# A change to a kernel

A Trainium2 kernel in raw Bass. Each change is traced through the code before it is run; then its result is given, and at the end why.

## The inputs

From the reference program:

~~~python
D_MODEL = 1024
BATCH = 1
SEQ = 256
DEPTH = 1
CHUNK = 64
CONV_CH = D_MODEL
CONV_K = 31
D_INNER = 2 * D_MODEL
HEAD_DIM = 64
N_HEADS = D_INNER // HEAD_DIM
N_GROUPS = 8
HEADS_PER_GROUP = N_HEADS // N_GROUPS
D_STATE = 128
SSM_CONV_K = 4
XBC_CH = D_INNER + 2 * N_GROUPS * D_STATE
FFN_HIDDEN = ((8 * D_MODEL // 3 + 255) // 256) * 256
RMS_EPS = 1e-6
LN_EPS = 1e-5
OFF_Z = 2 * CONV_CH
OFF_XBC = OFF_Z + D_INNER
OFF_DT = OFF_XBC + XBC_CH
OFF_GATE = OFF_DT + N_HEADS
IN_COLS = OFF_GATE + 2 * D_MODEL
LRU_HEADS = 16
LRU_HEAD_DIM = 64
D_LRU = LRU_HEADS * LRU_HEAD_DIM
SC_GROUPS = 8
SC_GROUP_DIM = 64
D_SC = SC_GROUPS * SC_GROUP_DIM
D_MIX = D_LRU + D_SC
D_IN = 2 * D_LRU + 3 * D_SC
LRU_CONV_WIDTH = 4
SC_CONV_WIDTH = 3
RG_C = 8.0
D_FF = 3 * D_MODEL
FFN_CONV_WIDTH = 3
EPS = 1e-6
_drawn_inputs = setup_inputs
def setup_inputs(seed=0):
    out = dict(first_inputs(seed))
    for name, value in second_inputs(seed + 1).items():
        if name != "x":
            out[name + "_2"] = value
    return out
def setup_inputs(seed=0):
    import zlib
    import numpy as np
    out = dict(_drawn_inputs(seed))
    spreads = {}
    factors = {'gate_b': 8.0,
     'glu_b': 4.783,
     'conv_ln_b': 5.726,
     'conv_pw_b': 3.452,
     'ssm_conv_b': 2.689,
     'norm1_g_2': 5.926,
     'lru_conv_b_2': 27.568,
     'lru_ba_2': 64.0,
     'lru_bx_2': 64.0,
     'norm2_g_2': 46.376,
     'final_g_2': 7.493}
    for name, (base, spread) in spreads.items():
        noise = np.random.default_rng([zlib.crc32(name.encode()), seed]).standard_normal(out[name].shape)
        drawn = base * np.exp(spread * noise) if base else spread * noise
        out[name] = jnp.asarray(drawn.astype(out[name].dtype))
    for name, factor in factors.items():
        out[name] = (out[name] * factor).astype(out[name].dtype)
    return out
~~~

## The kernel

This version passes the check below. Parts that the changes do not touch are left out, as marked.

~~~python
from contextlib import ExitStack
import numpy as np
import concourse.bass as bass
from concourse import mybir
F32 = mybir.dt.float32
F32R = mybir.dt.float32r
ALU = mybir.AluOpType
ACT = mybir.ActivationFunctionType
P = 128
T = 256
D = 1024
KD = D // P
TT = T // P
PIECE = 8 * P
RING = 8
# ... lines 16 to 18 left out
PAD = CONV_K - 1
# ... lines 20 to 25 left out
FFN = 2816
KF = FFN // P
D_LRU = 1024
D_SC = 512
KSC = D_SC // P
LRU_K = 4
SC_K = 3
# ... lines 33 to 35 left out
RMS_EPS = 1e-6
# ... lines 37 to 52 left out
LRUX0 = DOWN1 + KF
SC0 = LRUX0 + KD
LRUG0 = SC0 + 3 * KSC
# ... lines 56 to 98 left out
def split_order(p, turn=0):
    return sum(q not in NATIVE for q in range(p)) + 1 + (6 if p < GATES0 else 8) * turn
STAGED_FFN1 = KD
class Count:
    def __init__(self, sem):
        self.sem, self.n, self.turn = sem, 0, None
    def value(self):
        return self.n if self.turn is None else self.n + self.per * self.turn
    def up(self, instruction):
        instruction.then_inc(self.sem, 1)
        self.n += 1
        return self.value()
# ... lines 111 to 115 left out
def hybrid_kernel(nc, x_in, weights, params_in, w_dt, lru_w, consts, out):
    cs_dram = nc.dram_tensor("cs_dram", [HEADS + HPG, T], F32).ap()
    stack = ExitStack()
    with stack:
        def sb(name, shape, dt=F32, scope=stack):
            return scope.enter_context(nc.sbuf_tensor(name, shape, dt))
        def sem(name):
            return stack.enter_context(nc.semaphore(name))
# ... lines 124 to 127 left out
        h_hi = sb("h_hi", [P, KD, T], F32R)
        h_lo = sb("h_lo", [P, KD, T], F32R)
# ... lines 130 to 132 left out
        zero = sb("zero", [P, P], F32R)
        mean = sb("mean", [P, T])
        sq_sum = sb("sq_sum", [P, 2, T])
        moment = sb("moment", [P, TT])
        scale = sb("scale", [P, TT])
        stage = sb("stage", [P, 2, T])
        stage2 = sb("stage2", [P, 2, T])
        sp = sb("sp", [P, 8, KD])
        ident = cst[:, 0:P]
        ones = cst[:, P:2 * P]
# ... lines 143 to 149 left out
        sq_wide = sb("sq_wide", [P, KD, PAD + T])
# ... lines 151 to 158 left out
        xdt = sb("xdt", [P, TT, HPG, HD], scope=s3)
# ... lines 160 to 175 left out
        ig = sb("ig", [P, KD, T], scope=s5)
        a_t = sb("a_t", [P, KD, T], scope=s5)
        th = sb("th", [P, KD, T], scope=s5)
        bd = sb("bd", [P, KD, 2, P], scope=s5)
        sc = sb("sc", [P, KSC, T], scope=s5)
        lru = sb("lru", [P, KD, T], scope=s5)
        sc_sum = sb("sc_sum", [P, T], scope=s5)
        u2 = sb("u2", [P, 2, LRU_K - 1 + T], scope=s5)
        s5.close()
        xp, rg = sq_wide, m_wide
        def staging(k):
            return (stage if k % 4 < 2 else stage2)[:, k % 2, :]
        rs, rs2 = mean[:, :], sq_sum[:, 1, :]
        A = [stack.enter_context(nc.psum_tensor(f"A{i}", [P, 512], F32)) for i in range(4)]
# ... lines 190 to 196 stand in the diff
            return DOWN1 + 2 * KD + (DOWN1_REST * (m | 1) + DOWN1_REST - 1) // 8 + 1
        def out2_done(m):
            return OUT2 + KSC + (m | 1) + 1
        def splits_before(m, done, first, end):
# ... lines 201 to 210 stand in the diff
        hi_ready, lo_ready, pieces_done = sem("hi_ready"), sem("lo_ready"), sem("pieces_done")
        constants_written = sem("constants_written")
        squares_ready, sums_ready, squares_summed = sem("squares_ready"), sem("sums_ready"), sem("squares_summed")
        mean_ready, scale_ready, rstd_ready = sem("mean_ready"), sem("scale_ready"), sem("rstd_ready")
        staged, stage_hi, operand_ready = sem("staged"), sem("stage_hi"), sem("operand_ready")
        act_steps, dve_steps, pool_steps = sem("act_steps"), sem("dve_steps"), sem("pool_steps")
        dt_raw_ready, dt_raw_used, cs_ready, tok_psum, scale_read = (
            sem("dt_raw_ready"), sem("dt_raw_used"), sem("cs_ready"), sem("tok_psum"), sem("scale_read"))
        gates_ready, rs_ready, rs2_ready, scaled = sem("gates_ready"), sem("rs_ready"), sem("rs2_ready"), sem("scaled")
        dt_abs, dt_exp = sem("dt_abs"), sem("dt_exp")
        cs_stored, csrow_loaded = sem("cs_stored"), sem("csrow_loaded")
        gate_ready, pairs_drained, drained = sem("gate_ready"), sem("pairs_drained"), sem("drained")
        conv_ready, silu_ready = sem("conv_ready"), sem("silu_ready")
        cb_ready, cb_used, xt_ready, xdt_ready = sem("cb_ready"), sem("cb_used"), sem("xt_ready"), sem("xdt_ready")
        dec_ready, m_ready, y_ready, yz_ready = sem("dec_ready"), sem("m_ready"), sem("y_ready"), sem("yz_ready")
        ysq_ready, first_tap = sem("ysq_ready"), sem("first_tap")
        conv_operand_ready, mixed_ready = sem("conv_operand_ready"), sem("mixed_ready")
        m_copied = sem("m_copied")
        conv_sum_ready, centred, conv_norm, mix_drained = (
            sem("conv_sum_ready"), sem("centred"), sem("conv_norm"), sem("mix_drained"))
        x_new, lru_w_loaded, c_ready, sp_exp = sem("x_new"), sem("lru_w_loaded"), sem("c_ready"), sem("sp_exp")
        copied, xp_ready, bd_ready, bd_drained, a_ready, m2_ready, mult_ready, gelu_ready = (
            sem("copied"), sem("xp_ready"), sem("bd_ready"), sem("bd_drained"), sem("a_ready"), sem("m2_ready"),
# ... lines 234 to 239 stand in the diff
        def dcol(name, c):
            return par[:, bass.ds(c + AT[name], 1)]
        block = stack.enter_context(nc.Block())
        @block.sync
        def _(sp_):
            for half_x in range(2):
                ks = slice(half_x * KD // 2, (half_x + 1) * KD // 2)
                sp_.dma_start(x[:, ks, :], x_in[:, ks, :]).then_inc(x_loaded[half_x], 16)
            sp_.dma_start(par[:, :], params_in).then_inc(const_loaded, 16)
            sp_.dma_start(cst[:, :], consts).then_inc(const_loaded, 16)
            for p, src in enumerate(stream_order()):
                s = p % RING
                if p >= RING:
                    if p - RING in NATIVE:
                        sp_.wait_ge(pieces_done, p - RING + 1)
                    else:
                        sp_.wait_ge(lo_ready, split_order(p - RING))
# ... lines 257 to 264 left out
        def _(pool):
            nc.gpsimd.memset(half[:, :], -0.5).then_inc(constants_written, 1)
            nc.gpsimd.memset(zero[:, :].bitcast(F32), 0.0).then_inc(constants_written, 1)
# ... lines 268 to 270 left out
            def rsqrt(n):
                pool.wait_ge(mean_ready, n)
                nc.gpsimd.tensor_tensor(scale[:, :], moment[:, :], half[:, :], ALU.pow).then_inc(scale_ready, 1)
# ... lines 274 to 276 left out
        def _(pe):
            mm = nc.tensor.matmul
            def tile(slot, j, hi, lo, dst, first, last, free=False):
                wh = w_hi[:, slot, j * P:(j + 1) * P]
                wl = w_lo[:, slot, j * P:(j + 1) * P]
                mm(dst, wh, lo, start=first, stop=False, skip_group_check=free)
                mm(dst, wh, hi, start=False, stop=False, skip_group_check=free)
                return mm(dst, wl, hi, start=False, stop=last, skip_group_check=free)
            def native_loaded(p, turn=0):
                pe.wait_ge(loaded[p % RING], 16 * (p // RING + 1) + 16 * turn)
            def native_piece(p, dst, operand, ready=None):
                native_loaded(p)
                for k in range(KD):
                    if ready is not None:
                        pe.wait_ge(ready, k + 1)
                    ins = mm(dst, raw[:, p % RING, k * P:(k + 1) * P], operand[:, k, :], start=k == 0, stop=k == KD - 1)
                ins.then_inc(pieces_done, 1)
            def chunk_piece(p, turn, dst, hi, lo, operand=None):
                pe.wait_ge(lo_ready, split_order(p, turn))
                for k in range(KD):
                    if operand is not None:
                        pe.wait_ge(operand_ready, operand + k + 1)
                    ins = tile(p % RING, k, hi[:, k, :], lo[:, k, :], dst, k == 0, k == KD - 1)
                ins.then_inc(pieces_done, 1)
            def clear_accumulators():
                for b in range(4):
                    mm(B[:, b, :], zero[:, :], zero[:, :].unsqueeze(1).to_broadcast([P, 4, P]), start=True,
                       stop=False, skip_group_check=True)
            def first_two(p, operand):
                pe.wait_ge(lo_ready, split_order(p + 1))
                for k in range(KD):
                    pe.wait_ge(operand_ready, operand + k + 1)
                    for j in range(2):
# ... lines 310 to 322 stand in the diff
                stay_clocked(bank, 3)
                spread_scale(norm_n, norm_bank)
                stay_clocked(bank, after)
            def scaled_four(p, operand, summed_n, norm_n, banks, norm_bank):
                pe.wait_ge(lo_ready, split_order(p + 3))
                for k in range(KD):
                    pe.wait_ge(operand_ready, operand + k + 1)
                    for j in range(4):
                        ins = tile((p + j) % RING, k, h_hi[:, k, :], h_lo[:, k, :], banks[j], k == 0, k == KD - 1)
                        if k == KD - 1:
                            ins.then_inc(pieces_done, 1)
                chunk_piece(p + 4, 0, banks[4], h_hi, h_lo)
                summed_squares(summed_n, norm_bank)
                pe.wait_ge(lo_ready, split_order(p + 5))
                for k in range(KD):
# ... lines 338 to 361 stand in the diff
                for t in range(TT):
                    ins = mm(bank[:, t:t + 1], sq_sum[:, 0, t * P:(t + 1) * P], ones[:, 0:1], start=True, stop=True)
                ins.then_inc(sums_ready, 1)
            def spread_scale(n, bank=A[3]):
                pe.wait_ge(scale_ready, n)
                for t in range(TT):
                    ins = mm(bank[:, T + t * P:T + (t + 1) * P], scale[:, t:t + 1].to_broadcast([P, P]), ident, start=True,
                             stop=True)
                ins.then_inc(rstd_ready, 1)
            def stay_clocked(bank, n):
                for _ in range(n):
                    mm(bank, zero[:, :], zero[:, :].unsqueeze(1).to_broadcast([P, 4, P]), start=True, stop=True,
                       skip_group_check=True)
            pe.wait_ge(constants_written, 4)
            stay_clocked(A[2][:, :], 14)
            pe.wait_ge(const_loaded, 32)
            summed_squares(1)
            stay_clocked(A[2][:, :], 1)
            spread_scale(1)
            def first_native(p):
                native_loaded(p)
                native_loaded(p + 1)
                for k in range(KD):
                    pe.wait_ge(staged, k + 1)
                    for j in range(2):
                        ins = mm(A[j][:, 0:T], raw[:, p + j, k * P:(k + 1) * P], hf[:, k, :], start=k == 0,
                                 stop=k == KD - 1)
                        if k == KD - 1:
                            ins.then_inc(pieces_done, 1)
            first_native(GLU0)
            for c in range(KD):
                for j in range(2 if c else 0):
                    if c >= 2:
                        pe.wait_ge(pairs_drained, c - 1)
                    p, dst = GLU0 + 2 * c + j, A[2 * (c % 2) + j][:, 0:T]
# ... lines 397 to 428 left out
            def cb(g):
# ... lines 430 to 432 left out
                mm(A[3][:, T:T + P], gb[:, 0, P:T], gb[:, 1, P:T], start=True, stop=True).then_inc(cb_ready, 1)
# ... lines 434 to 449 left out
            def y_sums(g):
# ... lines 451 to 455 left out
                ins.then_inc(sums_ready, 1)
            def y_scale(g):
                spread_scale(g + 2)
            def out_piece(p, turn, g, c):
                native_loaded(p, turn)
                pe.wait_ge(scale_read, g + 2)
                for m in range(KD):
                    ins = mm(acc_out(m), raw[:, p % RING, m * P:(m + 1) * P], yn[:, c, :], start=False, stop=False,
                             skip_group_check=True)
                ins.then_inc(pieces_done, 1)
# ... lines 466 to 481 left out
            for s in range(2 * KD - EARLY):
# ... lines 483 to 487 left out
                if s == 9:
# ... lines 489 to 492 left out
                    ins.then_inc(sums_ready, 1)
# ... lines 494 to 517 left out
            for n in (6, 7):
                chunk_piece(UP1 + n, 0, UP1_BANKS[n], h_hi, h_lo)
# ... lines 520 to 524 left out
            for j in range(UP1_TURNS * 4, KF):
                up_pair(UP1, j, 0, staged, STAGED_FFN1 + j - 1)
            def down_turns(p, turns, operand):
                with pe.Fori(0, turns) as i:
                    for m in range(KD):
                        pe.wait_ge(lo_ready, split_order(p + m, i))
                        if m == 0:
                            pe.wait_ge(operand_ready, i * 8 + (operand + 8))
                        for k in range(8):
                            ins = tile((p + m) % RING, k, hid_hi[:, bass.ds(i * 8 + k, 1), :].rearrange("p a t -> p (a t)"),
                                       hid_lo[:, bass.ds(i * 8 + k, 1), :].rearrange("p a t -> p (a t)"),
                                       acc_out(m), False, False, True)
                        ins.then_inc(pieces_done, 1)
# ... lines 538 to 540 left out
            for n in range(DOWN1_REST * KD):
                p = DOWN1 + 2 * KD + n // 8
                m, k = n // DOWN1_REST, n % DOWN1_REST
                if n % 8 == 0:
                    pe.wait_ge(lo_ready, split_order(p))
                if m == 0:
                    pe.wait_ge(operand_ready, done1 + 2 * KD + k + 1)
                ins = tile(p % RING, n % 8, hid_hi[:, 2 * KD + k, :], hid_lo[:, 2 * KD + k, :], acc_out(m),
                           False, False, True)
                if n % 8 == 7:
                    ins.then_inc(pieces_done, 1)
            spread_residual(5, 13, A[2][:, :])
            ops = done1 + KF
            def block_gates(c):
# ... lines 555 to 580 stand in the diff
                p = OUT2 + n // 8
                m, k = n // KSC, n % KSC
                if n % 8 == 0:
                    native_loaded(p)
                if m == 0:
                    pe.wait_ge(sc_ready, k + 1)
                ins = mm(acc_out(m), raw[:, p % RING, n % 8 * P:(n % 8 + 1) * P], sc[:, k, :], start=False, stop=False,
                         skip_group_check=True)
                if n % 8 == 7:
                    ins.then_inc(pieces_done, 1)
            for m in range(KD):
                p = OUT2 + KSC + m
                native_loaded(p)
                for k in range(KD):
                    if m == 0:
                        pe.wait_ge(lru_ready, k + 1)
# ... lines 597 to 603 stand in the diff
                up_pair(UP2, j, 0, pairs_drained, KD + j - 1)
            with pe.Fori(1, UP2_TURNS) as i:
                for j in range(4):
# ... lines 607 to 613 stand in the diff
            own = Count(act_steps)
            def split_hi(p, turn=0):
                if p >= PIECES or p in NATIVE:
                    return
                s = p % RING
                act.wait_ge(loaded[s], 16 * (p // RING + 1) + 16 * turn)
                if p >= RING:
                    act.wait_ge(pieces_done, p + 1 - RING + 8 * turn)
                F(w_hi[:, s, :], raw[:, s, :], ACT.Copy).then_inc(hi_ready, 1)
            def split_stage(n, dst, turn=0, per=0):
                act.wait_ge(staged, n + 1 + per * turn)
                F(dst, stage[:, n % 2, :], ACT.Copy).then_inc(stage_hi, 1)
            for c in range(KD):
                act.wait_ge(x_loaded[c // (KD // 2)], 16)
                F(acc[:, c, :], x[:, c, :], ACT.Square).then_inc(squares_ready, 1)
            for p in range(2, 4):
                split_hi(p)
            for k in range(KD):
                act.wait_ge(staged, k + 1)
                F(h_hi[:, k, :], hf[:, k, :], ACT.Copy).then_inc(stage_hi, 1)
# ... lines 634 to 637 left out
            for c in range(KD):
                p = GLU0 + 2 * c
                split_hi(p + LEAD)
                act.wait_ge(pieces_done, p + 1)
                if c >= 2:
                    act.wait_ge(pairs_drained, c - 1)
                F(stage2[:, c % 2, :], A[2 * (c % 2)][:, 0:T], ACT.Sigmoid,
                  bias=col("glu_b", KD + c)).then_inc(gate_ready, 1)
                split_hi(p + 1 + LEAD)
                if c == 2:
                    act.wait_ge(dt_abs, 1)
                    n = own.up(F(dtw[0:HEADS, 4, :], dtw[0:HEADS, 3, :], ACT.Abs))
                    act.wait_ge(act_steps, n)
                    F(dtw[0:HEADS, 5, :], dtw[0:HEADS, 4, :], ACT.Exp, scale=-1.0).then_inc(dt_exp, 1)
# ... lines 652 to 661 left out
            def drain_input(s, o, p, turn):
                act.wait_ge(pieces_done, p + 1 + 8 * turn)
# ... lines 664 to 669 left out
            def first_taps(g):
                act.wait_ge(drained, drained_by(g, 3))
                dyn = not isinstance(g, int)
                for j in range(4):
# ... lines 674 to 676 left out
                    F(gb[:, j, :], ubuf[:, j, SSM_K - 1:], ACT.Identity, scale=w, bias=b).then_inc(first_tap, 1)
# ... lines 678 to 692 left out
            def exponents(g):
# ... lines 694 to 699 left out
                act.wait_ge(act_steps, n)
                load_csrow(g + 1)
            def decays(g):
                F(dec[:, :, :], dec[:, :, :], ACT.Exp, scale=-1.0).then_inc(dec_ready, 1)
# ... lines 704 to 728 left out
            def drain_gate(s, n, p):
                act.wait_ge(pieces_done, p + 1)
                F(gates[:, s, :], ring(n), ACT.Identity, bias=col("gate_b", s)).then_inc(drained, 1)
# ... lines 732 to 761 left out
            def conv_operand(c):
                act.wait_ge(conv_norm, c + 1)
                F(acc[:, c, :], acc[:, c, :], ACT.Silu, bias=col("conv_ln_b", c)).then_inc(conv_operand_ready, 1)
            for n in range(2 * KD - EARLY):
# ... lines 766 to 774 left out
                if n == 10:
                    for c in range(KD):
                        act.wait_ge(centred, c + 1)
                        F(v[:, c, 0:T], acc[:, c, :], ACT.Square).then_inc(squares_ready, 1)
# ... lines 779 to 781 left out
            for h in range(2):
                F(gates[:, h * KD:(h + 1) * KD, :], gates[:, h * KD:(h + 1) * KD, :], ACT.Sigmoid).then_inc(gates_ready, 1)
            staged_n = KD
            def mixed_high(m):
                act.wait_ge(mixed_ready, m + 1)
                F(h_hi[:, m, :], mixed[:, m, :], ACT.Copy).then_inc(stage_hi, 1)
# ... lines 788 to 793 left out
            def copy_and_square(src, dst_copy, dst_square):
                F(dst_square, src, ACT.Square).then_inc(squares_ready, 1)
                F(dst_copy, src, ACT.Copy).then_inc(m_copied, 1)
            for m in range(KD):
                split_hi(MIX0 + m + LEAD)
                act.wait_ge(pieces_done, MIX0 + m + 1)
                copy_and_square(A[(72 + m) % 3][:, 0:T], m_wide[:, m, :], sq_wide[:, m, 0:T])
            def residual_squares(n, first=0, end=0):
                for c in range(KD):
# ... lines 803 to 805 left out
                    F(sq_wide[:, c, 0:T], x[:, c, :], ACT.Square).then_inc(squares_ready, 1)
                for p in range(max(end - 2, 0), end):
                    split_hi(p + LEAD)
            def scaled_operand(n, gain, norm_n, scale_of_token):
                for c in range(KD):
                    act.wait_ge(x_new, n + c + 1)
                    F(h_hi[:, c, :], x[:, c, :], ACT.Identity, scale=col(gain, c)).then_inc(stage_hi, 1)
                    F(sq_wide[:, c, 0:T], x[:, c, :], ACT.Square).then_inc(squares_ready, 1)
                act.wait_ge(rstd_ready, norm_n)
                F(rs, scale_of_token, ACT.Copy).then_inc(rs_ready, 1)
            scaled_operand(0, "ffn_pre_g", 12, up1_rstd)
            def ffn_pair(p, turn, n, dst, dyn):
                split_hi(p + LEAD, turn)
                act.wait_ge(scaled, n - (STAGED_FFN1 - 1))
                F(stage2[:, (p // 2) % 2, :], stage2[:, (p // 2) % 2, :], ACT.Silu).then_inc(gate_ready, 1)
# ... lines 821 to 827 left out
            for j in range(4 * UP1_TURNS, KF):
                ffn_pair(UP1 + 2 * j, 0, staged_n + j, hid_hi[:, j, :], False)
            staged_n += KF
            n = own.up(F(sp[:, 0, :], col("lru_lambda_2", 0, KD), ACT.Abs))
            act.wait_ge(act_steps, n)
            F(sp[:, 1, :], sp[:, 0, :], ACT.Exp, scale=-1.0).then_inc(sp_exp, 1)
            for m in range(KD):
                for p in splits_before(m, down1_done, DOWN1, LRUX0):
                    split_hi(p + LEAD)
                act.wait_ge(pieces_done, down1_done(m))
                copy_and_square(acc_out(m), m_wide[:, m, :], sq_wide[:, m, 0:T])
            act.dma_start(bd[:, :, :, :], lru_w).then_inc(lru_w_loaded, 16)
            scaled_operand(KD, "norm1_g_2", 14, rstd)
            def lru_first_tap(c):
                act.wait_ge(copied, c + 1)
                F(xp[:, c, 0:T], u2[:, c % 2, LRU_K - 1:], ACT.Identity, scale=col("lru_conv_w_2", c * LRU_K + LRU_K - 1),
# ... lines 844 to 877 stand in the diff
                F(h_hi[:, k, :], staging(k), ACT.Copy).then_inc(stage_hi, 1)
            staged_n += KD
            def hid2_high(n, b):
                act.wait_ge(staged, n + (staged_n + 1))
                at = slice(n, n + 1) if isinstance(n, int) else bass.ds(n, 1)
                F(hid_hi[:, at, :].rearrange("p a t -> p (a t)"), stage[:, b, :], ACT.Copy).then_inc(stage_hi, 1)
            def gelu2(n, b):
                act.wait_ge(conv2_ready, n + 1)
                F(tap[0][:, b, :], tap[0][:, b, :], ACT.Gelu_apprx_tanh).then_inc(gelu_ready, 1)
            def ffn2_pair(j, i, first=False):
# ... lines 888 to 890 left out
                for half_ in range(2):
                    act.wait_ge(pieces_done, p + half_ + 1 + 8 * i)
# ... lines 893 to 895 left out
                    w2 = col("ffn_conv_w_2", at) if isinstance(n, int) else dcol("ffn_conv_w_2", at)
                    F(tap[half_][:, b, :], A[2 * b + half_][:, 0:T], ACT.Identity, scale=w2).then_inc(tap_ready, 1)
# ... lines 898 to 902 left out
            tap = (stage2, stage3)
# ... lines 904 to 915 left out
        def _(dve):
            V = nc.vector
            own = Count(dve_steps)
            def after(value):
                dve.wait_ge(dve_steps, value)
            def split_lo(p, turn=0):
# ... lines 922 to 924 left out
                dve.wait_ge(hi_ready, split_order(p, turn))
                V.tensor_tensor(w_lo[:, s, :], raw[:, s, :], w_hi[:, s, :].bitcast(F32), ALU.subtract).then_inc(lo_ready, 1)
            def operand_low(n, src, hi, lo):
                dve.wait_ge(stage_hi, n + 1)
                V.tensor_tensor(lo, src, hi.bitcast(F32), ALU.subtract).then_inc(operand_ready, 1)
            def moment_of(n, count, eps, src=sums):
                dve.wait_ge(sums_ready, n)
                return V.tensor_scalar(moment[:, :], src, 1.0 / count, eps, ALU.mult, ALU.add)
# ... lines 933 to 961 left out
            def add_square(src, n0, c):
# ... lines 963 to 965 left out
                dve.wait_ge(squares_ready, n0 + c + 1)
# ... lines 967 to 970 left out
            def add_squares_up():
                after(square_sum_at[1])
                V.tensor_tensor(sq_sum[:, 0, :], sq_sum[:, 0, :], sq_sum[:, 1, :], ALU.add).then_inc(squares_summed, 1)
            def sum_squares(src, n0):
                for c in range(KD):
                    add_square(src, n0, c)
                add_squares_up()
            sum_squares(acc, 0)
            moment_of(1, D, RMS_EPS).then_inc(mean_ready, 1)
# ... lines 980 to 1031 left out
            for c in range(KD):
                p = GLU0 + 2 * c
                dve.wait_ge(pieces_done, p + 2)
                dve.wait_ge(gate_ready, c + 1)
                V.scalar_tensor_tensor(v[:, c, PAD:], A[2 * (c % 2) + 1][:, 0:T], col("glu_b", c), stage2[:, c % 2, :],
                                       ALU.add, ALU.mult).then_inc(pairs_drained, 1)
# ... lines 1038 to 1065 left out
            def masked_scores(g):
                dve.wait_ge(cb_ready, g + 1)
                V.tensor_tensor(cbm[:, :], A[3][:, 0:3 * P], mask, ALU.mult).then_inc(cb_used, 1)
# ... lines 1069 to 1089 left out
            def y_mean(g):
                moment_of(g + 2, 2 * P, RMS_EPS).then_inc(mean_ready, 1)
            def y_normed(g, read=None):
                dyn = not isinstance(g, int)
                dve.wait_ge(rstd_ready, g + 2)
                if read is not None:
                    dve.wait_ge(pieces_done, read)
# ... lines 1097 to 1160 left out
            V.tensor_copy(tok[:, :, :], A[3][:, 0:5 * HEADS].rearrange("p (a b) -> p a b", a=5)).then_inc(scale_read, 1)
# ... lines 1162 to 1189 left out
            dve.wait_ge(sums_ready, 10)
# ... lines 1191 to 1194 left out
            moment_of(11, D, LN_EPS).then_inc(mean_ready, 1)
# ... lines 1196 to 1199 left out
            dve.wait_ge(pieces_done, PW0)
# ... lines 1201 to 1203 left out
            for m in range(KD + 2):
                if m < KD:
                    dve.wait_ge(pieces_done, PW0 + m + 1)
# ... lines 1207 to 1209 left out
                    V.scalar_tensor_tensor(stage2[:, m % 2, :], A[(64 + m) % 3][:, 0:T], col("conv_pw_b", m),
                                           gates[:, m, :], ALU.add, ALU.mult).then_inc(mix_drained, 1)
                if 1 <= m <= KD:
                    after(own.value() - (m < KD))
                    dve.wait_ge(mix_drained, m)
                    V.tensor_tensor(mixed[:, m - 1, :], stage[:, (m - 1) % 2, :], stage2[:, (m - 1) % 2, :],
                                    ALU.add).then_inc(mixed_ready, 1)
# ... lines 1217 to 1221 left out
            def residual_scaled(sums_n, norm_n, gain, next_gain, hi_n, copied_n, sums, rstd):
                moment_of(sums_n, D, RMS_EPS, sums).then_inc(mean_ready, 1)
                dve.wait_ge(rstd_ready, norm_n)
                last = []
                for c in range(KD + 2):
# ... lines 1227 to 1230 left out
                    for k in (0,) if c == 0 else range(max(c - 1, 1), min(c, KD)):
                        after(last[k])
                        V.tensor_tensor(x[:, k, :], x[:, k, :], m_wide[:, k, :], ALU.add).then_inc(x_new, 1)
                    if c >= 2:
                        dve.wait_ge(stage_hi, hi_n + c - 1)
                        V.scalar_tensor_tensor(h_lo[:, c - 2, :], x[:, c - 2, :], col(next_gain, c - 2),
                                               h_hi[:, c - 2, :].bitcast(F32), ALU.mult,
                                               ALU.subtract).then_inc(operand_ready, 1)
            def normed_operand(sums_n, norm_n, gain, hi_n):
                moment_of(sums_n, D, RMS_EPS).then_inc(mean_ready, 1)
                for p in range(UP2 - 2, UP2):
                    split_lo(p + LEAD)
                dve.wait_ge(rstd_ready, norm_n)
                for k in range(KD + 2):
                    if k >= 2:
                        operand_low(hi_n + k - 2, staging(k - 2), h_hi[:, k - 2, :], h_lo[:, k - 2, :])
                    if k < KD:
                        if k >= 4:
                            dve.wait_ge(operand_ready, hi_n + k - 3)
# ... lines 1250 to 1257 left out
            moment_of(13, D, RMS_EPS, up1_sums).then_inc(mean_ready, 1)
# ... lines 1259 to 1269 left out
            def ffn_pair(p, turn, pair, hi, lo, banks=None):
                b = (p // 2) % 2
                if banks is None:
                    banks = A[2 * b][:, 0:T], A[2 * b + 1][:, 0:T]
                dve.wait_ge(pieces_done, p + 1 + 8 * turn)
                dve.wait_ge(staged, pair + (STAGED_FFN1 - 1))
                V.tensor_tensor(stage2[:, b, :], banks[0], rs, ALU.mult).then_inc(scaled, 1)
                split_lo(p + LEAD, turn)
                dve.wait_ge(pieces_done, p + 2 + 8 * turn)
                dve.wait_ge(operand_ready, pair + (hi_n - 1))
                n = own.up(V.tensor_tensor(stage[:, b, :], banks[1], rs, ALU.mult))
                after(n)
                dve.wait_ge(gate_ready, pair + (KD + 1))
                V.tensor_tensor(stage[:, b, :], stage2[:, b, :], stage[:, b, :], ALU.mult).then_inc(staged, 1)
                split_lo(p + 1 + LEAD, turn)
                dve.wait_ge(stage_hi, pair + (hi_n + 1))
                V.tensor_tensor(lo, stage[:, b, :], hi.bitcast(F32), ALU.subtract).then_inc(operand_ready, 1)
# ... lines 1287 to 1294 left out
                             hid_lo[:, at, :].rearrange("p a t -> p (a t)"))
                own.leave(UP1_TURNS - 1)
            for j in range(4 * UP1_TURNS, KF):
                ffn_pair(UP1 + 2 * j, 0, j, hid_hi[:, j, :], hid_lo[:, j, :])
            hi_n += KF
            staged_n += KF
            for c in range(KD):
                for p in splits_before(c, down1_done, DOWN1, LRUX0):
                    split_lo(p + LEAD)
                if c == 0:
                    lru_rates()
# ... lines 1306 to 1312 stand in the diff
            def lru_input(c):
# ... lines 1314 to 1320 stand in the diff
                    if k:
                        after(n)
                    ins = V.scalar_tensor_tensor(xp[:, c, 0:T], u2[:, c % 2, k:k + T], col("lru_conv_w_2", c * LRU_K + k),
                                                 xp[:, c, 0:T], ALU.mult, ALU.add)
                    if k < LRU_K - 2:
                        n = own.up(ins)
                    else:
                        ins.then_inc(xp_ready, 1)
            lru_input(0)
            lru_input(1)
            lru_conv(0)
            split_lo(LRUX0 + LEAD)
            lru_conv(1)
            split_lo(LRUX0 + 1 + LEAD)
            for c in range(2, KD):
                lru_input(c)
                split_lo(LRUX0 + c + LEAD)
                lru_conv(c)
            own.up(V.tensor_tensor(rs2, rs, rs, ALU.mult))
            after(own.value())
            prod = u2
            for n_ in range(3 * KSC):
                k, j = n_ // 3, n_ % 3
                if j == 0:
# ... lines 1345 to 1351 stand in the diff
                    dve.wait_ge(pieces_done, SC0 + n_ + 1)
                    if k == 0:
# ... lines 1354 to 1362 stand in the diff
                        after(n)
                        n = own.up(V.scalar_tensor_tensor(sc_sum[:, :], prod[:, 0, 1 + q:1 + q + T],
                                                          col("sc_conv_w_2", k * SC_K + q), sc_sum[:, :], ALU.mult,
                                                          ALU.add))
                    after(n)
                    n = own.up(V.tensor_tensor(sc_sum[:, :], sc_sum[:, :], rs, ALU.mult))
# ... lines 1369 to 1398 stand in the diff
            lru_output(KD - 1)
            def add_accumulated(done, n0, first=0, end=0):
                for m in range(0, KD, 2):
                    for p in splits_before(m, done, first, end - 2):
                        split_lo(p + LEAD)
                    dve.wait_ge(pieces_done, done(m))
                    for c in (m, m + 1):
                        V.tensor_tensor(x[:, c, :], x[:, c, :], acc_out(c), ALU.add).then_inc(x_new, 1)
                    for c in (m, m + 1):
                        add_square(sq_wide, n0, c)
                add_squares_up()
# ... lines 1410 to 1413 left out
            tap = (stage2, stage3)
            def hid2_product(n, b):
                dve.wait_ge(gelu_ready, n + (KD + 1))
                dve.wait_ge(pairs_drained, n + (KD + 1))
                V.tensor_tensor(stage[:, b, :], tap[0][:, b, :], tap[1][:, b, :], ALU.mult).then_inc(staged, 1)
            def hid2_low(n, b):
                dve.wait_ge(stage_hi, n + (hi_n + 1))
                at = slice(n, n + 1) if isinstance(n, int) else bass.ds(n, 1)
                V.tensor_tensor(hid_lo[:, at, :].rearrange("p a t -> p (a t)"), stage[:, b, :],
                                hid_hi[:, at, :].rearrange("p a t -> p (a t)").bitcast(F32),
                                ALU.subtract).then_inc(operand_ready, 1)
# ... lines 1425 to 1464 left out
            moment_of(17, D, RMS_EPS).then_inc(mean_ready, 1)
# ... lines 1466 to 1572 left out
~~~

## The check

Each version is built for the chip and then run in the instruction-level simulator with its race detector on. The run must end, and the outputs must be finite and agree with the reference within bounds. A version can fail by a data race, a semaphore race, a deadlock, NaN or inf, wrong values, a read of memory that it has not written, or a refusal by the build. The simulator fills memory that was never written with NaN and refuses most reads of bytes that still belong to an earlier tile.

## Change 1, to the kernel above

~~~diff
--- before.py
+++ after.py
@@ -190,7 +190,6 @@
         B = stack.enter_context(nc.psum_tensor("B", [P, 4, 512], F32))
         sums = A[3][:, 0:TT]
         rstd = A[3][:, T:2 * T]
-        new_sums = B[:, 0, 0:TT]
         def acc_out(m):
             return B[:, m // 2, (m % 2) * T:(m % 2 + 1) * T]
         def down1_done(m):
@@ -201,10 +200,13 @@
             return range(done(m - 1) + 1 if m else first, min(done(m) + 1, end))
         UP1_BANKS = [A[n][:, 0:T] for n in range(4)] + [B[:, n, 0:T] for n in (1, 2, 0, 3)]
         up1_sums, up1_rstd = B[:, 3, 0:TT], B[:, 3, T:2 * T]
-        def whole_bank(n):
-            return A[n % 8][:, :] if n % 8 < 4 else B[:, n % 8 - 4, :]
-        def eight_banks(n):
-            return whole_bank(n)[:, 0:T]
+        LRU_BANKS = [A[n][:, 0:T] for n in range(3)] + [B[:, n, 0:T] for n in range(4)] + [A[3][:, 0:T]]
+        SC_BANKS = [A[0][:, 0:T]] + [B[:, n, 0:T] for n in range(4)] + [A[3][:, 0:T]]
+        GATE_BANKS = [A[n][:, 0:T] for n in (1, 2, 0, 3)]
+        def block_bank(c):
+            return A[1 + c % 2]
+        def sc_bank(n):
+            return SC_BANKS[n % 6]
         loaded = [sem(f"loaded{i}") for i in range(RING)]
         x_loaded = [sem("x_loaded0"), sem("x_loaded1")]
         const_loaded, wdt_loaded = sem("const_loaded"), sem("wdt_loaded")
@@ -234,6 +236,7 @@
             sem("mult_ready"), sem("gelu_ready"))
         sc_copied, tap_ready, conv2_ready = sem("sc_copied"), sem("tap_ready"), sem("conv2_ready")
         lru_tap, sc_ready, lru_ready = sem("lru_tap"), sem("sc_ready"), sem("lru_ready")
+        sc_x_used = sem("sc_x_used")
         out_ready, stored = sem("out_ready"), sem("stored")
         def col(name, c, n=1):
             return par[:, AT[name] + c:AT[name] + c + n]
@@ -310,13 +313,6 @@
                         ins = tile((p + j) % RING, k, h_hi[:, k, :], h_lo[:, k, :], A[j][:, 0:T], k == 0, k == KD - 1)
                         if k == KD - 1:
                             ins.then_inc(pieces_done, 1)
-            def sum_square(n0, k):
-                pe.wait_ge(squares_ready, n0 + k + 1)
-                for t in range(TT):
-                    ins = mm(new_sums[:, t:t + 1], sq_wide[:, k, t * P:(t + 1) * P], ones[:, 0:1], start=False,
-                             stop=k == KD - 1, skip_group_check=True)
-                if k == KD - 1:
-                    ins.then_inc(sums_ready, 1)
             def spread_residual(summed_n, norm_n, bank, after=8, norm_bank=A[3]):
                 stay_clocked(bank, 8)
                 summed_squares(summed_n, norm_bank)
@@ -338,24 +334,6 @@
                     if k == 5:
                         spread_scale(norm_n, norm_bank)
                     ins = tile((p + 5) % RING, k, h_hi[:, k, :], h_lo[:, k, :], banks[5], k == 0, k == KD - 1)
-                ins.then_inc(pieces_done, 1)
-            def scaled_start(p, operand, n0, norm_n):
-                pe.wait_ge(lo_ready, split_order(p + 1))
-                mm(new_sums, zero[:, :], zero[:, 0:TT], start=True, stop=False, skip_group_check=True)
-                for k in range(KD):
-                    pe.wait_ge(operand_ready, operand + k + 1)
-                    for j in range(2):
-                        ins = tile((p + j) % RING, k, h_hi[:, k, :], h_lo[:, k, :], A[j][:, 0:T], k == 0, k == KD - 1)
-                        if k == KD - 1:
-                            ins.then_inc(pieces_done, 1)
-                    if k:
-                        sum_square(n0, k - 1)
-                sum_square(n0, KD - 1)
-                pe.wait_ge(lo_ready, split_order(p + 2))
-                for k in range(KD):
-                    if k == 5:
-                        spread_scale(norm_n)
-                    ins = tile((p + 2) % RING, k, h_hi[:, k, :], h_lo[:, k, :], A[2][:, 0:T], k == 0, k == KD - 1)
                 ins.then_inc(pieces_done, 1)
             def summed_squares(n, bank=A[3]):
                 pe.wait_ge(squares_summed, n)
@@ -555,26 +533,36 @@
                 pe.wait_ge(xp_ready, c + 1)
                 if c == 0:
                     pe.wait_ge(lru_w_loaded, 16)
-                mm(whole_bank(c)[:, 0:T], bd[:, c, 0, :], xp[:, c, 0:T], start=True, stop=True)
-                mm(whole_bank(c)[:, T:2 * T], bd[:, c, 1, :], xp[:, c, 0:T], start=True, stop=True).then_inc(bd_ready, 1)
-            scaled_start(LRUX0, ops, 5 * KD, 14)
+                if c >= 2:
+                    pe.wait_ge(bd_drained, c - 1)
+                mm(block_bank(c)[:, 0:T], bd[:, c, 0, :], xp[:, c, 0:T], start=True, stop=True)
+                mm(block_bank(c)[:, T:2 * T], bd[:, c, 1, :], xp[:, c, 0:T], start=True, stop=True).then_inc(bd_ready, 1)
+            scaled_four(LRUX0, ops, 6, 14, LRU_BANKS, A[3])
+            chunk_piece(LRUX0 + 6, 0, LRU_BANKS[6], h_hi, h_lo)
             pe.wait_ge(rs_ready, 2)
-            for c in range(3, KD):
-                chunk_piece(LRUX0 + c, 0, eight_banks(c), h_hi, h_lo)
-                if c >= 4:
-                    block_gates(c - 4)
+            chunk_piece(LRUX0 + 7, 0, LRU_BANKS[7], h_hi, h_lo)
+            for c in range(2):
+                pe.wait_ge(copied, c + 2)
+                block_gates(c)
+            consumed = sc_copied, sc_x_used, sc_ready
             for n in range(3 * KSC):
-                if n < 8:
-                    pe.wait_ge(bd_drained, n + 1)
+                if n < 6:
+                    pe.wait_ge(copied, n + 3 if n else 1)
                 else:
-                    pe.wait_ge(sc_ready, (n - 8) // 3 + 1)
-                chunk_piece(SC0 + n, 0, eight_banks(n), h_hi, h_lo)
-                if n < 4:
-                    block_gates(4 + n)
+                    pe.wait_ge(consumed[(n - 6) % 3], (n - 6) // 3 + 1)
+                chunk_piece(SC0 + n, 0, sc_bank(n), h_hi, h_lo)
+                if n < KD - 2:
+                    block_gates(n + 2)
+            pe.wait_ge(bd_drained, KD)
             for c in range(KD):
-                pe.wait_ge(sc_ready, (c + 4) // 3 + 1)
-                chunk_piece(LRUG0 + c, 0, eight_banks(c + 4), h_hi, h_lo)
-            pe.wait_ge(gelu_ready, 4)
+                if c == 2:
+                    pe.wait_ge(sc_copied, KSC - 1)
+                elif c == 3:
+                    pe.wait_ge(sc_ready, KSC)
+                elif c >= 4:
+                    pe.wait_ge(scaled, KF + c - 3)
+                chunk_piece(LRUG0 + c, 0, GATE_BANKS[c % 4], h_hi, h_lo)
+            pe.wait_ge(sc_ready, KSC)
             clear_accumulators()
             ops += KD
             for n in range(KSC * KD):
@@ -597,7 +585,7 @@
                     ins = mm(acc_out(m), raw[:, p % RING, k * P:(k + 1) * P], lru[:, k, :], start=False, stop=False,
                              skip_group_check=True)
                 ins.then_inc(pieces_done, 1)
-            spread_residual(6, 15, A[2][:, :], 5)
+            spread_residual(7, 15, A[2][:, :], 5)
             first_two(UP2, ops)
             up_pair(UP2, 1, 0)
             for j in range(2, 4):
@@ -607,7 +595,7 @@
                     up_pair(UP2, j, i, pairs_drained, i * 4 + (KD + j - 1))
             clear_accumulators()
             down_turns(DOWN2, KF2 // 8, ops + KD)
-            spread_residual(7, 16, A[2][:, :], 0)
+            spread_residual(8, 16, A[2][:, :], 0)
         @block.scalar
         def _(act):
             F = nc.scalar.activation
@@ -844,34 +832,32 @@
                   bias=col("lru_conv_b_2", c)).then_inc(lru_tap, 1)
             def lru_gates(c):
                 act.wait_ge(bd_ready, c + 1)
-                F(rg[:, c, :], whole_bank(c)[:, 0:T], ACT.Sigmoid, bias=col("lru_ba_2", c)).then_inc(act_steps, 1)
+                F(rg[:, c, :], block_bank(c)[:, 0:T], ACT.Sigmoid, bias=col("lru_ba_2", c)).then_inc(act_steps, 1)
                 own.n += 1
-                F(ig[:, c, :], whole_bank(c)[:, T:2 * T], ACT.Sigmoid, bias=col("lru_bx_2", c)).then_inc(bd_drained, 1)
+                F(ig[:, c, :], block_bank(c)[:, T:2 * T], ACT.Sigmoid, bias=col("lru_bx_2", c)).then_inc(bd_drained, 1)
             for c in range(KD):
                 split_hi(LRUX0 + c + LEAD)
                 lru_first_tap(c)
-                if c >= 5:
-                    lru_gates(c - 5)
             for n in range(3 * KSC):
+                if n < KD:
+                    lru_gates(n)
                 split_hi(SC0 + n + LEAD)
-                if n < 5:
-                    lru_gates(KD - 5 + n)
-                if 5 <= n < 9:
+                if 7 <= n < 11:
                     act.wait_ge(c_ready, 1)
                     act.wait_ge(bd_drained, KD)
-                    for c in range(2 * n - 10, 2 * n - 8):
+                    for c in range(2 * n - 14, 2 * n - 12):
                         own.up(F(a_t[:, c, :], rg[:, c, :], ACT.Exp, scale=sp[:, 7, c:c + 1]))
                         own.up(F(th[:, c, :], rg[:, c, :], ACT.Tanh, scale=sp[:, 7, c:c + 1]))
-                if n == 8:
+                if n == 10:
                     act.wait_ge(act_steps, own.n)
                     F(rg[:, :, :], a_t[:, :, :], ACT.Square).then_inc(a_ready, 1)
-                if n == 11:
-                    act.wait_ge(m2_ready, 1)
-                    F(th[:, :, :], th[:, :, :], ACT.Sqrt, scale=-1.0).then_inc(mult_ready, 1)
             for c in range(KD):
                 split_hi(LRUG0 + c + LEAD)
                 act.wait_ge(scaled, KF + c + 1)
                 F(stage2[:, c % 2, :], stage2[:, c % 2, :], ACT.Gelu_apprx_tanh).then_inc(gelu_ready, 1)
+                if c == 0:
+                    act.wait_ge(m2_ready, 1)
+                    F(th[:, :, :], th[:, :, :], ACT.Sqrt, scale=-1.0).then_inc(mult_ready, 1)
             residual_squares(2 * KD, OUT2, UP2)
             for k in range(KD):
                 act.wait_ge(staged, staged_n + k + 1)
@@ -1306,7 +1292,8 @@
                 add_square(sq_wide, 4 * KD, c)
             add_squares_up()
             residual_scaled(14, 13, "ffn_post_g", "norm1_g_2", hi_n, KD, sums, rstd)
-            moment_of(15, D, RMS_EPS, new_sums).then_inc(mean_ready, 1)
+            sum_squares(sq_wide, 5 * KD)
+            moment_of(15, D, RMS_EPS).then_inc(mean_ready, 1)
             hi_n += KD
             after(own.up(V.memset(u2[:, :, 0:LRU_K - 1], 0.0)))
             dve.wait_ge(rs_ready, 2)
@@ -1314,7 +1301,7 @@
                 dve.wait_ge(pieces_done, LRUX0 + c + 1)
                 if c >= 2:
                     dve.wait_ge(xp_ready, c - 1)
-                V.tensor_tensor(u2[:, c % 2, LRU_K - 1:], eight_banks(c), rs, ALU.mult).then_inc(copied, 1)
+                V.tensor_tensor(u2[:, c % 2, LRU_K - 1:], LRU_BANKS[c], rs, ALU.mult).then_inc(copied, 1)
             def lru_conv(c):
                 dve.wait_ge(lru_tap, c + 1)
                 for k in range(LRU_K - 1):
@@ -1345,7 +1332,7 @@
                     dve.wait_ge(pieces_done, SC0 + n_ + 1)
                     if k >= 2:
                         dve.wait_ge(sc_ready, k - 1)
-                    V.tensor_tensor(stage2[:, k % 2, :], eight_banks(n_), rs2, ALU.mult).then_inc(sc_copied, 1)
+                    V.tensor_tensor(stage2[:, k % 2, :], sc_bank(n_), rs2, ALU.mult).then_inc(sc_copied, 1)
                 split_lo(SC0 + n_ + LEAD)
                 if j == 1:
                     dve.wait_ge(sc_copied, k + 1)
@@ -1354,9 +1341,9 @@
                         dve.wait_ge(xp_ready, KD)
                     else:
                         dve.wait_ge(sc_ready, k)
-                    n = own.up(V.tensor_tensor(prod[:, 0, SC_K:SC_K + T], stage2[:, k % 2, :], eight_banks(n_),
-                                               ALU.mult))
-                    after(n)
+                    V.tensor_tensor(prod[:, 0, SC_K:SC_K + T], stage2[:, k % 2, :], sc_bank(n_),
+                                    ALU.mult).then_inc(sc_x_used, 1)
+                    dve.wait_ge(sc_x_used, k + 1)
                     n = own.up(V.tensor_scalar(sc_sum[:, :], prod[:, 0, 1:1 + T], col("sc_conv_w_2", k * SC_K), None,
                                                ALU.mult))
                     for q in range(1, SC_K):
@@ -1369,30 +1356,30 @@
                 if j == 2:
                     dve.wait_ge(pieces_done, SC0 + n_ + 1)
                     after(n)
-                    V.tensor_tensor(sc[:, k, :], sc_sum[:, :], eight_banks(n_), ALU.mult).then_inc(sc_ready, 1)
-                if n_ == 7:
+                    V.tensor_tensor(sc[:, k, :], sc_sum[:, :], sc_bank(n_), ALU.mult).then_inc(sc_ready, 1)
+                if n_ == 9:
                     dve.wait_ge(bd_drained, KD)
                     own.up(V.tensor_tensor(ig[:, :, :], ig[:, :, :], xp[:, :, 0:T], ALU.mult))
-                if n_ == 10:
-                    dve.wait_ge(a_ready, 1)
-                    V.scalar_tensor_tensor(th[:, :, :], rg[:, :, :], 1.0, th[:, :, :], ALU.add,
-                                           ALU.mult).then_inc(m2_ready, 1)
             dve.wait_ge(sc_ready, KSC)
             def lru_output(c):
                 dve.wait_ge(gelu_ready, c + 1)
                 V.tensor_tensor(lru[:, c, :], xp[:, c, 0:T], stage2[:, c % 2, :], ALU.mult).then_inc(lru_ready, 1)
+            dve.wait_ge(a_ready, 1)
+            V.scalar_tensor_tensor(th[:, :, :], rg[:, :, :], 1.0, th[:, :, :], ALU.add,
+                                   ALU.mult).then_inc(m2_ready, 1)
             for c in range(KD):
                 dve.wait_ge(pieces_done, LRUG0 + c + 1)
                 if c >= 2:
                     dve.wait_ge(lru_ready, c - 1)
-                V.tensor_tensor(stage2[:, c % 2, :], eight_banks(c + 4), rs, ALU.mult).then_inc(scaled, 1)
+                V.tensor_tensor(stage2[:, c % 2, :], GATE_BANKS[c % 4], rs, ALU.mult).then_inc(scaled, 1)
                 split_lo(LRUG0 + c + LEAD)
-                if c == 0:
+                if c == 1:
                     dve.wait_ge(mult_ready, 1)
                     after(own.value())
                     after(own.up(V.tensor_tensor(ig[:, :, :], ig[:, :, :], th[:, :, :], ALU.mult)))
-                n = own.up(V.tensor_tensor_scan(xp[:, c, 0:T], a_t[:, c, :], ig[:, c, :], 0.0, ALU.mult, ALU.add))
+                    own.up(V.tensor_tensor_scan(xp[:, 0, 0:T], a_t[:, 0, :], ig[:, 0, :], 0.0, ALU.mult, ALU.add))
                 if c:
+                    n = own.up(V.tensor_tensor_scan(xp[:, c, 0:T], a_t[:, c, :], ig[:, c, :], 0.0, ALU.mult, ALU.add))
                     after(n - 1)
                     lru_output(c - 1)
             after(n)
~~~

### Trace

1. Hunks in order.
- `new_sums` goes. `whole_bank`/`eight_banks` become `LRU_BANKS`, `SC_BANKS`, `GATE_BANKS`, `block_bank`, `sc_bank` (PSUM A0-A3, B0-B3).
- Semaphore `sc_x_used` is added.
- `sum_square` and `scaled_start` are removed from PE.
- PE: `scaled_four(LRUX0, ops, 6, 14, LRU_BANKS, A[3])`, then pieces 6 and 7, gates in A1/A2, a ring of six SC banks, a ring of four gate banks. The wait on `gelu_ready` 4 becomes `sc_ready` KSC.
- `spread_residual` numbers go 6→7 and 7→8.
- ACT: `lru_gates(n)` moves into the SC loop, Exp/Tanh to n = 7..10, Square to n = 10, Sqrt to gate c = 0.
- DVE: `sum_squares(sq_wide, 5 * KD)`; bank names; ig*xp moves to n_ = 9, the m2 product after the SC loop, ig*th and scan 0 to c = 1.

2. Bank names. LRU: 0:A0, 1:A1, 2:A2, 3:B0, 4:B1, 5:B2, 6:B3, 7:A3. SC n%6: 0:A0, 1:B0, 2:B1, 3:B2, 4:B3, 5:A3. Gates c%4: A1, A2, A0, A3. Blocks: even c A1, odd c A2. Each output is at most 256 fp32 in half a bank, or two halves for block gates, which fits the one-bank rule. No printed line still uses a removed name; left-out lines cannot be checked.

3. Count of sums. Does `summed_squares(6, A[3])` find its increment? The last earlier number is `spread_residual(5, 13, ...)`. DVE's new `sum_squares(sq_wide, 5 * KD)` ends in `add_squares_up`, giving `squares_summed` 6; the two later sums become 7 and 8, as PE now waits. `sums_ready` still gets one increment per sum: 15, 16, 17, the last matching `moment_of(17, ...)`. Squares numbered 5*KD+1.. are those of `scaled_operand(KD, ...)`, the same n0 the removed PE code used. The counts agree.

4. `sq_sum` reuse. DVE overwrites `sq_sum` for sum 6 after `moment_of(14)` inside `residual_scaled` waited `sums_ready` 14, so PE has read sum 5. `rs2` is `sq_sum[:, 1, :]`; it is written after `moment_of(15)` waited `sums_ready` 15, which follows the final add. `xp` is `sq_wide`: ACT's first tap waits `copied`, incremented after that same wait, so DVE's reads of the squares are complete. The inner lines of `add_square` are left out.

5. Does `scaled_four` ask for a piece not yet split? It needs LRUX0+5 before `spread_scale`, while DVE splits LRUX0+LEAD only after `lru_input`, which needs `rs_ready` 2. So LEAD must be at least 6. Its definition is left out. A body of this shape already exists for UP1, and `ffn_pair` splits `UP1 + LEAD` only once products of UP1 are done and scaled, while UP1+5 is needed before the scale; that points to LEAD of at least 6. With 6, the down1 loop's `splits_before(..., LRUX0)` reaches LRUX0+5. Piece LRUX0+6 is split after `lru_conv(0)`, which needs the scale spread within `scaled_four`, already issued; LRUX0+7 is split after `lru_conv(1)`. Neither needs a later PE instruction.

6. Bank A3 in this phase. `summed_squares` writes A3[0:TT] after `squares_summed` 6, which DVE issues after its reads of `rstd` for norm 13. The `moment_of(15)` read precedes `mean_ready`, hence `scale_ready`, hence the spread. ACT reads `rstd` into `rs` and increments `rs_ready`; PE waits `rs_ready` 2 before piece 7 starts A3. Piece 6 is in B3 meanwhile, so no bank is shared by two engines.

7. B0 at the first k of `scaled_four`: acc_out(0..1) lived there. PE waits `operand_ready` ops+1, which follows ACT's h_hi write, issued after all the `copy_and_square` reads on ACT's FIFO. B1 to B3 come later still.

8. Block gates 0 and 1. c = 0 writes A1 after `copied` 2 (LRU piece 1 read); c = 1 writes A2 after `copied` 3 (LRU piece 2). c = 2 reuses A1 after `bd_drained` 1, raised by the second of ACT's two reads; the first is ahead of it in ACT's FIFO. c = 7 waits `bd_drained` 6, for A2 from c = 5. Correct.

9. SC first round. n = 0: `copied` 1, A0, LRU 0. n = 1: `copied` 4, B0, LRU 3. n = 4: `copied` 7, B3, LRU 6. n = 5: `copied` 8, A3, LRU 7. Second round: n = 6 `sc_copied` 1 (piece 0), n = 7 `sc_x_used` 1 (piece 1), n = 8 `sc_ready` 1 (piece 2), n = 11 `sc_ready` 2 (piece 5). Each semaphore belongs to the consumer of exactly the piece six before.

10. Cycle hunt. ACT at SC n waits `bd_ready` n+1, that is `block_gates(n)`, issued after SC piece n-2. That piece was split at index n-8 and needs the consumer of piece n-8, both earlier. PE `block_gates(2)` waits ACT `lru_gates(0)`, issued after ACT's eight first taps; those need `copied` 8, and all LRU pieces are issued by then. PE piece SC0+6 needs DVE's split at n_ = 0, whose high half ACT issues after `lru_gates(0)`, needing only `bd_ready` 1. DVE n_ = 9 waits `bd_drained` 8, from ACT n = 7, whose `block_gates(7)` follows SC piece 5. No cycle.

11. ACT's Exp/Tanh at n = 7 waits `bd_drained` KD, all issued by `lru_gates(7)` at the head of n = 7. Channels 2n-14..2n-13 for n = 7..10 cover 0..7. Square overwrites rg at n = 10 after `act_steps` reaches own.n, covering the Tanh reads. DVE's m2 waits `a_ready`, so th and rg are complete.

12. `sc_x_used` in place of `after(n)`: increments come only from DVE's prod write, waited as k+1 before the taps read prod. RAW on the same engine is closed by a semaphore, which the Trainium skill's Vector-engine page says DRAIN does not do. The next prod write waits `sc_ready` k.

13. Gate pieces. c = 0 and 1: A1, A2 after `bd_drained` 8. c = 2: A0, last used by SC 6, k = 2, `sc_copied` 3 = KSC-1. c = 3: A3, last SC 11, `sc_ready` 4. c = 4: `scaled` KF+1, gate 0 read; c = 7: KF+4, gate 3. `clear_accumulators` touches B only; its last users are SC 7..10. SC 7's bank and SC 8's were read before, SC 9 and 10 before the `sc_ready` 4 chain. `sc_ready` KSC closes it, so the `gelu_ready` wait was only needed by the old B placement.

14. Gate loop on DVE. c = 0: scale, split LRUG0+6. ACT c = 0: gelu, then `m2_ready` 1, already issued by DVE before the loop, then Sqrt. DVE c = 1 splits LRUG0+7 (ACT issues that high half after Sqrt), then takes `mult_ready`. ig*th is waited, scan 0 counted, scan 1 gives n; `after(n - 1)` covers scan 0 before `lru_output(0)`. c = 2 waits `lru_ready` 1 before overwriting stage2[0]. Last: c = 7 outputs 6; `after(n)` then outputs 7. ig*xp at n_ = 9 is covered by `after(own.value())`, also before scan 0 overwrites xp.

15. After it, `stay_clocked(A[2])` and A3 sums follow the waits on `lru_ready` 8 in the OUT2 loop, so gate reads of A2 and A3 are finished.

16. Weighing: no fault found. The riskiest new access is piece LRUX0+7 starting A3 while `rstd` sits in the same bank, closed by `pe.wait_ge(rs_ready, 2)`. The remaining risk is in left-out lines, chiefly LEAD and `add_square`. The forecast is that the version will pass.

Verdict before the run: it passes the check (chance of passing: 88 in 100).

### Result

The version passed the check. It also gave the right result on a Trainium2 chip.

## Why change 1 passed

A near version failed with a data race:

~~~text
RaceCondition: Single-core race (core 0)
READ(sq_sum) without proper synchronization with prior op WRITE(sq_sum) which is DVE instruction #1023, but this READ is only synchronized with DVE instructions through #1010.
Prior Instruction I-9024 : DVE TensorTensor wait:S[dve_steps]>=520 out=[dt.float32@sq_sum_set:[[512, 128], [1, 256]]] in=[dt.float32@sq_wide_set+1144:[[2288, 128], [1, 256]], dt.float32@sq_sum_set:[[512, 128], [1, 256]]] op=AluOpType.add  update:S[dve_steps]++1
[cut]
~~~

From that version to this one:

~~~diff
--- before.py
+++ after.py
@@ -586,5 +586,5 @@
                              skip_group_check=True)
                 ins.then_inc(pieces_done, 1)
-            spread_residual(6, 15, A[2][:, :], 5)
+            spread_residual(7, 15, A[2][:, :], 5)
             first_two(UP2, ops)
             up_pair(UP2, 1, 0)
@@ -596,5 +596,5 @@
             clear_accumulators()
             down_turns(DOWN2, KF2 // 8, ops + KD)
-            spread_residual(7, 16, A[2][:, :], 0)
+            spread_residual(8, 16, A[2][:, :], 0)
         @block.scalar
         def _(act):
~~~

The change moves the square sum for norm 14 from PE, where `sum_square` read each channel itself, to DVE with `sum_squares(sq_wide, 5 * KD)`. Its `add_squares_up` raises `squares_summed` once more, so this sum is number 6 and the two residual sums after it are 7 and 8. `pe.wait_ge(squares_summed, n)` is a ≥ wait: a stale number is met by an earlier sum and holds nothing back. The waits in `scaled_four(LRUX0, ops, 6, 14, LRU_BANKS, A[3])`, `spread_residual(7, 15, ...)` and `spread_residual(8, 16, ...)` match that count. This rule comes from the code.

The near version kept 6 and 7 in the last two. PE's read after OUT2 could then start on sum 6 while DVE was still adding sum 7. The message fits: the unordered write is a DVE add into half 0 of `sq_sum`, reading `sq_wide` at 1144 = 4 × 286, so channel 4 of a sum still under way. The reader's engine is cut; likely it is PE in that `summed_squares`. The call for norm 16 had the same slip, though the message need not concern it.

PSUM reuse holds as well. For instance, `pe.wait_ge(rs_ready, 2)` keeps LRU piece 7 out of A3 until ACT has copied `rstd`. The version also gave the right result on a chip.

The trace in hindsight. The forecast was right. Step 3 decided it: the new DVE sum takes number 6 and the two later ones become 7 and 8, exactly what the near version got wrong, although step 16 named the A3 access as riskiest instead. Recounted: 1144 / 286 = 4; gate c = 7 waits KF+4; SC 11 waits `sc_ready` 2. Step 5 inferred LEAD of at least 6 from a UP1 call that is not printed, step 10 relied on 6, and step 4 left the body of `add_square` open. The pass settles that no deadlock or race arises there in the simulator run; it does not print LEAD.

To carry over. When a change adds one more increment to a counting semaphore in mid-kernel, renumber every later wait on it: a ≥ wait left one too low passes on the earlier increment and, where nothing else orders the two, leaves the buffer's reader unordered with its writer.
